# A change to a kernel

A Trainium2 kernel in Tile for eight cores. Each change is traced through the code before it is run; then its result is given, and at the end why.

## The inputs

From the reference program:

~~~python
D_MODEL = 1024
BATCH = 1
SEQ = 256
DEPTH = 2
MIX_WIDTH = D_MODEL
ATT_WIDTH = MIX_WIDTH // 2
FOURIER_WIDTH = MIX_WIDTH - ATT_WIDTH
N_HEADS = 8
HEAD_DIM = ATT_WIDTH // (2 * N_HEADS)
V_HEAD_DIM = 2 * HEAD_DIM
N_FGROUPS = 4
FGROUP_DIM = FOURIER_WIDTH // N_FGROUPS
IN_COLS = 3 * ATT_WIDTH + FOURIER_WIDTH
D_FF = ((8 * D_MODEL + 3 * 256 - 1) // (3 * 256)) * 256
Q_BLOCK = 128
LN_EPS = 1e-5
SUBLN_EPS = 1e-5
ALPHA = (2.0 * DEPTH) ** 0.25
BETA = (8.0 * DEPTH) ** -0.25
LAMBDA_STD = 0.1
DEPTH_2 = 1
N_ATTN_HEADS = 8
HEAD_DIM_2 = 64
ATTN_WIDTH = N_ATTN_HEADS * HEAD_DIM_2
N_CONV_GROUPS = 8
CONV_GROUP_DIM = 64
CONV_WIDTH = N_CONV_GROUPS * CONV_GROUP_DIM
CONV_KSIZE = 3
D_FF_2 = 2816
N_SUBLAYERS = 3
N_MOD = 3
EPS = 1e-6
FFN_RES_WEIGHT = 0.5
MIX_IN_WIDTH = 3 * CONV_WIDTH + 3 * ATTN_WIDTH + 2 * D_MODEL
_drawn_inputs = setup_float32
def setup_float32(seed=0):
    out = dict(first_inputs(seed))
    for name, value in second_inputs(seed + 1).items():
        if name != "x":
            out[name + "_2"] = value
    return out
def setup_float32(seed=0):
    import zlib
    import numpy as np
    out = dict(_drawn_inputs(seed))
    spreads = {}
    factors = {'ln_in_g': 4.515,
     'ln_in_b': 3.253,
     'lam_params': 4.548,
     'subln_g': 8.0,
     'b_f': 8.0,
     'ln1_g': 3.511,
     'ln1_b': 3.409,
     'ln2_g': 3.604,
     'ln2_b': 3.498,
     'norm1_g_2': 8.0,
     'norm2_g_2': 7.262,
     'b_merge_2': 8.0,
     'norm3_g_2': 64.0,
     'final_g_2': 7.961,
     'w_attn_out_2': 3.144}
    for name, (base, spread) in spreads.items():
        noise = np.random.default_rng([zlib.crc32(name.encode()), seed]).standard_normal(out[name].shape)
        drawn = base * np.exp(spread * noise) if base else spread * noise
        out[name] = __import__('jax').numpy.asarray(drawn.astype(out[name].dtype))
    for name, factor in factors.items():
        out[name] = (out[name] * factor).astype(out[name].dtype)
    return out
def setup_inputs():
    return {k: jnp.asarray(v).astype(jnp.bfloat16) for k, v in setup_float32(0).items()}
~~~

## The kernel

This version passes the check below. Parts that the changes do not touch are left out, as marked.

~~~python
import math
import numpy as np
import ml_dtypes
import concourse.bass as bass
from concourse import mybir
BF = mybir.dt.bfloat16
HF = mybir.dt.float16
F32 = mybir.dt.float32
I32 = mybir.dt.int32
ALU = mybir.AluOpType
ACT = mybir.ActivationFunctionType
AX = ("core_a", "core_b", "hbm")
ALPHA = 4.0 ** 0.25
NG = 2
N = 16
TG = 128
MF = [(0, 128), (128, 128), (224, 128)]
MAGIC = float(0x5F3759DF)
def input_shard_spec():
    return {
        "x": (None, AX, None),
        "w_f": (None, ("core_a", "core_b"), None, "hbm"),
# ... lines 23 to 33 left out
def _bf(a):
    return np.ascontiguousarray(np.asarray(a, np.float32).astype(ml_dtypes.bfloat16))
def _hf(a):
    return np.ascontiguousarray(np.asarray(a, np.float32).astype(np.float16))
def kernel(tc, ins, outs):
    nc = tc.nc
    out = outs[0]
    V, S, T, SY, GP = nc.vector, nc.scalar, nc.tensor, nc.sync, nc.gpsimd
    GROUPS = [list(range(8))]
# ... lines 43 to 65 left out
    with tc.sbuf_pool(name="w", bufs=1) as wp, tc.sbuf_pool(name="a", bufs=2) as ap, tc.sbuf_pool(name="a1", bufs=1) as a1, \
            tc.psum_pool(name="ps", bufs=1) as pp:
        def wt(shape, name, dt=BF):
            return wp.tile(shape, dt, name=name)
        def ps_mm(shape, dt=F32):
            return pp.tile(shape, dt, tag="mm", bufs=4, name="psmm")
        def ps_y(shape, dt=F32):
            return pp.tile(shape, dt, tag="y", bufs=2, name="psy")
        def ps_s(shape, dt=F32):
            return pp.tile(shape, dt, tag="s", bufs=2, name="pss")
        S.preload_act_table_set("natural_log_exp_and_others")
        xo = [ap.tile([N, 1024], BF, name=f"xo{j}", tag="part", bufs=2) for j in range(NG)]
# ... lines 78 to 87 left out
        ident, i32, i16, i64, iahi, ialo = (cm[:, k] for k in range(6))
# ... lines 89 to 93 left out
        wz = wt([128, 512], "wz")
# ... lines 95 to 109 left out
        win, wo, wg, wu, wd = {}, {}, {}, {}, {}
        loads = []
        def dyn(ap3, off, n):
            return ap3[:, :, bass.ds(pid * n + off, n)]
        def colsrc(t):
            return t.rearrange("(c p) f -> p c f", p=128)
        def q_load(dst, src, us):
            loads.append((dst, src, us))
# ... lines 118 to 128 left out
        def load_win(l):
            src = colsrc(ins["w_in"][l])
            q_load(win[l][0][:, :, 0:64], lambda: dyn(src, 0, 64), 0.73)
            q_load(win[l][0][:, :, 64:128], lambda: dyn(src, 1024, 64), 0.73)
            q_load(win[l][1][:], lambda: dyn(src, 512, 64), 0.73)
            for c in (0, 4):
                q_load(win[l][2][:, c:c + 4], lambda c=c: src[:, c:c + 4, bass.ds((pid // 2) * 128 + 1536, 128)], 0.73)
        def load_wo(l):
            src = ins["w_o"][l]
            q_load(wo[l][0:64, :].bitcast(BF), lambda: src[bass.ds(pid * 64, 64), :], 0.4)
            q_load(wo[l][64:128, :].bitcast(BF), lambda: src[bass.ds(pid * 64 + 512, 64), :], 0.4)
# ... lines 140 to 170 left out
        def q_prm(src, r0, n, c0=0, w=128):
            GP.dma_start(out=prow[r0:r0 + n, c0:c0 + w], in_=src)
# ... lines 173 to 209 left out
        for dst, off, n in ((wmB[:, :, 0:64], 1536, 64), (wmC[:, :, 0:64], 2048, 64),
                            (wmB[:, :, 64:128], 2560, 64), (wmC[:, :, 64:128], 0, 64),
                            (wmA[:, :, 0:64], 512, 64), (wmA[:, :, 64:128], 1024, 64),
                            (wmGa[:], 3072, 128), (wmGb[:], 4096, 128)):
            q_load(dst, lambda off=off, n=n: dyn(msrc, off, n), 0.73 if n == 64 else 1.46)
        q_load(wca[0:64], lambda: ins["w_conv_out_2"][0].rearrange("(r p) d -> p r d", p=64), 0.73)
        q_load(wca[64:128], lambda: ins["w_attn_out_2"][0].rearrange("(r p) d -> p r d", p=64), 0.73)
# ... lines 217 to 219 left out
        SYNC = mybir.DependencyInfo(mybir.DependencyClass.Sync, mybir.DependencyReason.DATA)
        def pump1(after=None):
            dst, src, us = loads[state["i"]]
            state["i"] += 1
            d = SY.dma_start(out=dst, in_=src())
            if after is not None:
                tc.add_manual_dep(d.ins, after.ins.name, SYNC, reason="pace loads")
            return us
        def pump(us, after=None):
            while us > 0 and state["i"] < len(loads):
                us -= pump1(after)
        def pump_to(n, after=None):
            while state["i"] < n:
                pump1(after)
        P = wt([128, 128], "P", F32)
        def pv(c0):
            return P[:, c0:c0 + 8]
        def bc(a):
            return a.unsqueeze(2).to_broadcast([128, 8, N])
        def bcn(a):
            return a.unsqueeze(1).to_broadcast([128, 8, N])
# ... lines 241 to 249 left out
        E = mybir.EngineType
        with tc.collective(replica_groups=GROUPS, shared_outs=shared, sems=45) as cc, \
                tc.manual_schedule(engines={E.PE, E.Activation, E.DVE, E.Pool, E.SP}):
            semi = iter(cc.sems)
            def gather(dst, src, pat):
                s = next(semi)
                inc = cc.remote_dma_broadcast_einops(dst, src, remote_sem=s, repeat=pat)
                cc.wait_inc(s, inc, acquire=[dst])
            def ag_x(i, j, xb):
                gather(Xb[i][:, :, j, :], xb.rearrange("p c n -> p (c n)"), "R p f -> S p R f")
            def ag_r(i, j, r):
                gather(Rr[i % 4][:, j], r, "R p n -> S p R n")
            def rows(i, j):
                return Rr[i % 4][:, j].rearrange("p s n -> p (s n)")
            def rs(i, j, part):
                s = next(semi)
                inc = cc.remote_dma_broadcast_einops(Rb[i][j][:], part, remote_sem=s,
                                                     rearrange="R p S f -> S p R f")
                cc.wait_inc(s, inc, acquire=[Rb[i][j][:]])
            def warm(n):
                ps = ps_mm([128, 512])
                for _ in range(n):
                    T.matmul(ps[:], lhsT=wz[:, 0:128], rhs=wz[:], start=True, stop=True)
            def sumres(res):
                ps = ps_s([128, 8, N])
                o = ps[:].rearrange("p c n -> p (c n)")
                hi, lo = (r.rearrange("p c n -> p (c n)") for r in res)
                T.matmul(o, lhsT=iahi, rhs=hi, start=True, stop=False, skip_group_check=True)
                T.matmul(o, lhsT=ialo, rhs=hi, start=False, stop=False, skip_group_check=True)
                T.matmul(o, lhsT=iahi, rhs=lo, start=False, stop=False, skip_group_check=True)
                return ps
            def sumr(i, j, st, ps=None):
                fresh = ps is None
                if fresh:
                    ps = ps_s([128, 8, N])
                o = ps[:].rearrange("p c n -> p (c n)")
                for r in range(8):
                    T.matmul(o, lhsT=st, rhs=Rb[i][j][:, r, :], start=(r == 0 and fresh), stop=(r == 7),
                             skip_group_check=True)
                return ps[:]
            def new_h():
                return ap.tile([128, 8, N], F32, name="h", bufs=6)
            def new_xb():
                return ap.tile([128, 8, N], HF, name="xb", bufs=6)
            def new_t():
                return ap.tile([128, 8, N], F32, name="hc", bufs=4)
            def tt(o, a, b, op):
                return V.tensor_tensor(o, a, b, op)
            def mean8(*srcs, tag=ps_mm):
                st = tag([128, len(srcs), N])
                for k, src in enumerate(srcs):
                    for c in range(8):
                        T.matmul(st[:, k, :], lhsT=ones, rhs=src[:, c], start=(c == 0), stop=(c == 7))
                return [st[:, k, :] for k in range(len(srcs))]
            def square(y):
                yb = ap.tile([128, 8, N], BF, name="yb1")
                S.activation(yb[:], y, ACT.Square)
                return yb
            def rinv(st, eps, k=0):
                n, w = st.shape
                r = ap.tile([n, w], F32, name="ln_r", bufs=4)
                S.activation(r[:], st, ACT.Ln, bias=eps[0:n, :])
                bias = {"bias": lnr[k][0:n, :]} if k else {}
                return r, S.activation(r[:], r[:], ACT.Exp, scale=-0.5, **bias)
            H = [None, None]
            def gpt(o, a, b, op):
                return GP.tensor_tensor(o, a, b, op)
            def split_h(j, t):
                hi, lo = new_xb(), new_xb()
                GP.tensor_copy(hi[:], t[:])
                gpt(lo[:], t[:], hi[:], ALU.subtract)
                H[j] = (hi[:], lo[:])
            def ln_first(ys, g, b, pumpB):
                ymr = []
                for j in range(NG):
                    y = ys[j]
                    yb2 = ap.tile([128, 2, 8, N], BF, name="yb2")
                    S.copy(yb2[:, 0], y)
# ... lines 328 to 331 left out
                    m2 = ap.tile([128, N], F32, name="ln_m2")
                    S.activation(m2[:], stm, ACT.Square)
                    m = ap.tile([128, N], F32, name="ln_m")
                    S.copy(m[:], stm)
                    var = ap.tile([128, N], F32, name="ln_var")
                    V.scalar_tensor_tensor(var[:], stq, 1e-5, m2[:], ALU.add, ALU.subtract)
                    r = ap.tile([128, N], F32, name="ln_r", bufs=4)
# ... lines 339 to 346 left out
                    if j == 1:
                        pump(pumpB, last)
                    ymr.append((t, xb))
                warm(6)
                for prm in prms[2:]:
                    q_prm(*prm)
                for j in range(NG):
                    t, xb = ymr[j]
                    mh, = mean8(xb[:])
                    tt(t[:], t[:], bcn(mh), ALU.subtract)
                    gpt(t[:], t[:], bc(b), ALU.add)
                    split_h(j, t)
            def ln_hop(i, st, g, bcen, pumpB, seq, fill0=None, fill1=None, cen=None, mid=(None, None)):
                res = [sumres(h) for h in H]
                if cen is not None:
                    csum(("d", cen, 0), wd[cen][0], V)
                    for k in (1, 2):
                        csum(("d", cen, k), wd[cen][k])
                if fill0:
                    fill0()
                hs = [None, None]
                def head(j):
                    y = sumr(i, j, st, res[j])
                    xb = new_xb()
                    tt(xb[:], y, bc(g), ALU.mult)
                    ag_x(i + 1, j, xb[:])
                    if mid[j]:
                        mid[j]()
                    hs[j] = [xb, new_t(), y, square(y)]
                def keep(j):
                    tt(hs[j][1][:], hs[j][2], bc(g), ALU.mult)
                def tail(j):
                    xb, t, y, yb = hs[j]
                    st, mg = mean8(yb[:], xb[:])
                    r, last = rinv(st, eps5, 5)
                    ag_r(i + 1, j, r[:])
                    if j == 1:
                        pump(pumpB, last)
                    tt(t[:], t[:], bcn(mg), ALU.subtract)
                    def post():
                        gpt(t[:], t[:], bcn(r[:]), ALU.mult)
                        gpt(t[:], t[:], bc(bcen), ALU.add)
                        split_h(j, t)
                    posts.append(post)
                posts = []
                def finish():
                    tail(1)
                    return posts
                head(0)
                head(1)
                keep(0)
                keep(1)
                if cen is not None:
                    for k in range(3):
                        csub(("d", cen, k), wd[cen][k], V)
                if fill1:
                    fill1()
                tail(0)
                if seq:
                    return finish
                return finish()
            pump_to(n_start)
            xt = [pp.tile([128, 8, N], BF, tag="s", bufs=2, name="pss") for _ in range(NG)]
            for j in range(NG):
                for c in range(8):
                    T.transpose(xt[j][:, c, :], xo[j][:, c * 128:(c + 1) * 128], cb16[0:16, 0, 0:16])
            P0 = wt([128, 16], "P0", F32)
            pt = ps_mm([128, 128], BF)
            T.transpose(pt[:, 0:16], prow0[:], cb16[0:16, 0, 0:16])
            V.tensor_copy(P0[:], pt[:, 0:16])
            ln_first([x[:] for x in xt], P0[:, 0:8], P0[:, 8:16], 11.5)
            ABt = wt([128, 2, 128], "AB", HF)
            AB = [ABt[:, l] for l in range(2)]
            neglam, subg = [wt([128, 1], f"nl{l}", F32) for l in range(2)], [wt([64, 1], f"sg{l}", F32) for l in range(2)]
            def prep_ab():
                p = ps_mm([128, 2, 2, 64])
                for l in range(2):
                    T.matmul(p[:, l, 0], lhsT=C128, rhs=wf[:, l], start=True, stop=True)
                    T.matmul(p[:, l, 1], lhsT=S128, rhs=wf[:, l], start=True, stop=True)
                return lambda: S.copy(ABt[:], p[:].rearrange("p l a b -> p l (a b)"))
            le = wt([128, 4], "le", F32)
            def prep_lam():
                lp = wt([128, 2, 2, 32], "lp", F32)
                for l in range(2):
                    V.tensor_tensor(lp[:, l], lamr[:, l, 0::2], lamr[:, l, 1::2], ALU.mult)
                ls = wt([128, 4], "ls", F32)
                V.reduce_sum(ls[:], lp[:].rearrange("p l a d -> p (l a) d"), axis=mybir.AxisListType.X)
                S.activation(le[:], ls[:], ACT.Exp)
            def prep_lam2():
                for l in range(2):
                    li = 0.8 - 0.6 * math.exp(-0.3 * l)
                    V.scalar_tensor_tensor(neglam[l][:], le[:, 2 * l + 1:2 * l + 2], -li, le[:, 2 * l:2 * l + 1], ALU.add, ALU.subtract)
            PM = wt([128, 4], "PM", F32)
            def prep_pm():
                pt = ps_mm([128, 4], BF)
                T.transpose(pt[:], prowM[:], cb16[0:4, 0, 0:4])
                V.tensor_copy(PM[:], pt[:])
                for l in range(2):
                    li = 0.8 - 0.6 * math.exp(-0.3 * l)
                    V.tensor_scalar(subg[l][:], PM[0:64, 2 + l:3 + l], 1.0 - li, None, ALU.mult)
            P16 = wt([128, 128], "P16", HF)
            P5 = wt([128, 48], "P5", F32)
            bcen = wt([128, 48], "bcen", F32)
            def prep_p():
                pt = ps_mm([128, 128], BF)
                T.transpose(pt[:], prow[:], identb)
                def copies():
                    V.tensor_copy(P[:], pt[:])
                    V.tensor_copy(P16[:], P[:])
                    V.tensor_scalar(P5[:], P[:, 16:64], 2.0 ** -5, None, ALU.mult)
                return copies
            def prep_p2():
                pm = ps_y([128, 48])
                T.matmul(pm[:], lhsT=ones, rhs=P16[:, 32:80], start=True, stop=True)
                bm = wt([128, 6], "bm", F32)
                return lambda: prep_p3(pm, bm)
            def prep_p3(pm, bm):
                V.reduce_sum(bm[:], pm[:].rearrange("p (a c) -> p a c", c=8), axis=mybir.AxisListType.X)
                V.tensor_tensor(bcen[:].rearrange("p (a c) -> p a c", c=8), P[:, 32:80].rearrange("p (a c) -> p a c", c=8),
                                bm[:].unsqueeze(2).to_broadcast([128, 6, 8]), ALU.subtract)
            def center_sum(w, acc):
                b = w.bitcast(BF)
                S.activation(b, b, ACT.Identity, accum_out=acc)
            cacc = {}
            def csum(key, w, eng=None):
                n = w.shape[0]
                cacc[key] = wt([n, 1], f"cacc{len(cacc)}", F32)
                if eng is V:
                    V.reduce_sum(cacc[key][:], w.bitcast(BF), axis=mybir.AxisListType.X)
                else:
                    center_sum(w, cacc[key][:])
            def csub(key, w, eng):
                acc, b = cacc[key][:], w.bitcast(BF)
                if eng is S:
                    S.mul(acc, acc, -1.0 / 1024)
                    S.activation(w, b, ACT.Identity, bias=acc)
                elif eng is GP:
                    GP.tensor_scalar(acc, acc, 1.0 / 1024, None, ALU.mult)
                    GP.tensor_tensor(w, b, acc.to_broadcast([w.shape[0], 1024]), ALU.subtract)
                else:
                    V.tensor_scalar(acc, acc, 1.0 / 1024, None, ALU.mult)
                    V.tensor_scalar(w, b, acc, None, ALU.subtract)
            NB = 64
            def bias_mm(pb, cols, v):
                for k, (get, n) in cols:
                    for c in range(8):
                        T.matmul(pb[0:n, k, :], lhsT=get(c), rhs=v[:, c:c + 1].to_broadcast([128, NB]), start=(c == 0), stop=(c == 7))
            Bf = {}
            def ffn_bias_steps(l, v, half):
                w = (wg, wu)[half][l]
                pb = ps_mm([128, 3, NB])
                for m, (m0, mf) in enumerate(MF):
                    bias_mm(pb, [(m, (lambda c: w[c // 2][:, c % 2, m0:m0 + mf], mf))], v)
                    yield
                B = ap.tile([128, 3], F32, name=f"Bf{half}")
                V.tensor_copy(B[:], pb[:, :, 0])
                Bf[l, half] = B
                yield
            def ffn_bias(l, v, half):
                for _ in ffn_bias_steps(l, v, half):
                    pass
            def nat(a, j):
                return a.rearrange("p (s j n) -> p s j n", s=8, j=2)[:, :, j, :]
            def proj1(ps, w, X, ncol, j):
                for c in range(8):
                    m = T.matmul(nat(ps, j), lhsT=w[:, c, 0:ncol], rhs=X[:, :, j, c * N:(c + 1) * N],
                                 start=(c == 0), stop=(c == 7))
                return m
            BANKS = ((0, 3), (3, 6), (6, 8))
            def part_mm(srcs, ws, allocs):
                ys = [al([128, c1 - c0, TG]) for al, (c0, c1) in zip(allocs, BANKS)]
                last = len(srcs) - 1
                for y, (c0, c1) in zip(ys, BANKS):
                    for m in range(len(srcs)):
                        for c in range(c0, c1):
                            T.matmul(y[:, c - c0, :], lhsT=ws[m][:, c * 128:(c + 1) * 128], rhs=srcs[m],
                                     start=(m == 0 and c == c0), stop=(m == last), skip_group_check=True)
                return ys
            def part_send(i, j, ys):
                part = ap.tile([128, 8, 8, N], HF, name="part", tag="part", bufs=2)
                for y, (c0, c1), cp in zip(ys, BANKS, (S.copy, V.tensor_copy, S.copy)):
                    last = cp(part[:, :, c0:c1, :], y[:].rearrange("p c (s n) -> p s c n", s=8))
                rs(i, j, part[:].rearrange("p s c n -> p s (c n)"))
                if j == 1:
                    pump(GAP.get(i, 0.0), last)
                return last
            GAP = {0: 0.1, 2: 0.1, 5: 0.1}
            YA, YB = (ps_y, ps_y, ps_s), (ps_mm, ps_mm, ps_mm)
            def ffn(i, l, fin=None, posts=()):
                X = Xb[i]
                lns = lnsc[1 if l == "b" else 0]
                bg = Bf[l, 0]
                def mms(ps, w, j):
                    for m, (m0, mf) in enumerate(MF):
                        for c in range(8):
                            T.matmul(ps[0:mf, m, :].rearrange("p (s n) -> p s n", s=8), lhsT=w[c // 2][:, c % 2, m0:m0 + mf],
                                     rhs=X[:, :, j, c * N:(c + 1) * N], start=(c == 0), stop=(c == 7))
                def scale_r(t, ps, j):
                    V.tensor_tensor(t[:], ps[:], rows(i, j).unsqueeze(1).to_broadcast([128, 3, TG]), ALU.mult)
                def silu1(g, j):
                    t = ap.tile([128, 3, TG], F32, name="tg")
                    gc = ap.tile([128, 3, TG], F32, name="gc")
                    scale_r(t, g, j)
                    for m in range(3):
                        V.tensor_scalar(gc[:, m], t[:, m], bg[:, m:m + 1], -40.0, ALU.add, ALU.max)
                    S.activation(gc[:], gc[:], ACT.Exp, scale=-1.0)
                    S.activation(gc[:], gc[:], ACT.Ln, bias=one1[:])
                    S.activation(gc[:], gc[:], ACT.Exp, scale=-1.0, bias=lns[:])
                    return gc, t
                def silu2(gct):
                    gc, t = gct
                    gpt(t[:], t[:], bg[:].unsqueeze(2).to_broadcast([128, 3, TG]), ALU.add)
                    for ms in (slice(0, 2), slice(2, 3)):
                        gpt(gc[:, ms], t[:, ms], gc[:, ms], ALU.mult)
                def glu(gct, u, j):
                    bu = Bf[l, 1]
                    gc, t = gct[0], ap.tile([128, 3, TG], F32, name="tu_")
                    act = ap.tile([128, 3, TG], HF, name="act")
                    scale_r(t, u, j)
                    for m in range(3):
                        V.scalar_tensor_tensor(act[:, m], t[:, m], bu[:, m:m + 1], gc[:, m], ALU.add, ALU.mult)
                    return [act[:, m, :] for m in range(3)]
                wdl = wd[l]
                gA = ps_mm([128, 3, TG])
                if l == 0:
                    ada_in()
                    csum(("o", 1), wo[1][:])
                    csub(("o", 1), wo[1][:], V)
                for p in posts:
                    p()
                mms(gA, wg[l], 0)
                if fin:
                    for p in fin():
                        p()
                cA = silu1(gA, 0)
                silu2(cA)
                gB = ps_mm([128, 3, TG])
                mms(gB, wg[l], 1)
                cB = silu1(gB, 1)
                uA = ps_mm([128, 3, TG])
                mms(uA, wu[l], 0)
                aA = glu(cA, uA, 0)
                uB = ps_mm([128, 3, TG])
                mms(uB, wu[l], 1)
                silu2(cB)
                aB = glu(cB, uB, 1)
                ysA = part_mm(aA, wdl, YA)
                part_send(i, 0, ysA)
                ysB = part_mm(aB, wdl, YB)
                part_send(i, 1, ysB)
            bt = wt([128, 80], "bt", F32)
            ca = wt([128, 8], "ca", HF)
            mo = wt([128, 9], "mo", F32)
            mod = wt([128, 9, 8], "mod", F32)
            Gm, gatem = [wt([128, 8], f"G{k}", F32) for k in range(3)], [mod[:, 3 * k + 2] for k in range(3)]
            shm = [mod[:, 3 * k] for k in range(3)]
            sh16 = wt([128, 3, 8], "sh16", HF)
            gG = [wt([128, 8], f"gG{k}", F32) for k in range(3)]
            Gs = [wt([128, 8], f"Gs{k}", F32) for k in range(3)]
            ct = wt([128, 8], "ct", F32)
            def ada_in():
                pt = ps_mm([128, 128], BF)
                T.transpose(pt[:, 0:72], brow[0:72, :], cb16[0:72, 0, 0:72])
                T.transpose(pt[:, 72:80], crow[0:8, :], cb16[0:8, 0, 0:8])
                S.copy(bt[:], pt[:, 0:80])
                V.tensor_scalar(ct[:], pt[:, 72:80], -40.0, None, ALU.max)
                S.activation(ct[:], ct[:], ACT.Exp, scale=-1.0)
                S.activation(ct[:], ct[:], ACT.Ln, bias=one1[:])
                S.activation(ct[:], ct[:], ACT.Exp, scale=-1.0)
                gpt(ca[:], ct[:], bt[:, 72:80], ALU.mult)
            def ada_mm(ms):
                pm = ps_mm([128, len(ms), NB])
                for k, m in enumerate(ms):
                    for c in range(8):
                        T.matmul(pm[:, k, :], lhsT=wada[c // 2][:, c % 2, m * 128:(m + 1) * 128],
                                 rhs=ca[:, c:c + 1].to_broadcast([128, NB]), start=(c == 0), stop=(c == 7))
                return lambda: V.tensor_copy(mo[:, ms[0]:ms[-1] + 1], pm[:, :, 0])
            def ada_out():
                V.tensor_tensor(mod[:].rearrange("p a c -> p (a c)"), Ab[:].rearrange("p r m -> p (r m)"), bt[:, 0:72], ALU.add)
                V.tensor_copy(sh16[:], mod[:, 0::3])
                V.scalar_tensor_tensor(Gm[0][:], mod[:, 1], 1.0, pv(80), ALU.add, ALU.mult)
            def ada_out2():
                for k in (1, 2):
                    V.scalar_tensor_tensor(Gm[k][:], mod[:, 3 * k + 1], 1.0, pv(80 + 8 * k), ALU.add, ALU.mult)
                for k in range(3):
                    V.tensor_scalar(Gs[k][:], Gm[k + 1][:] if k < 2 else pv(104), 2.0 ** -8, None, ALU.mult)
                for k in range(3):
                    V.tensor_tensor(gG[k][:], gatem[k], Gs[k][:], ALU.mult)
            Bm1 = wt([128, 3], "Bm1", F32)
            def mix_bias(k0, k1):
                pb = ps_mm([128, 3, NB])
                wqv, wk, wuu = win[1]
                bias_mm(pb, [(k, (lambda c, w=w: w[:, c, :], n)) for k, (w, n) in enumerate(((wk, 64), (wqv, 128), (wuu, 128)))][k0:k1],
                        P16[:, 64:72])
                if k0 == 0:
                    bmix.append(lambda: [V.tensor_copy(Bm1[0:64, 0:1], pb[0:64, 0:1, 0]), V.tensor_copy(Bm1[:, 1:2], pb[:, 1:2, 0])])
                else:
                    bmix.append(lambda: V.tensor_copy(Bm1[:, 2:3], pb[:, 2:3, 0]))
            bmix = []
            def mix1(hop, l, Bm=None, fin=None):
                X = Xb[hop]
                wqv, wk, wuu = win[l]
                pss = [[ps_y([128, 256]) for _ in range(2)], [ps_s([128, 256]) for _ in range(2)]]
                pqv, pk, pu = ps_mm([128, 256]), ps_mm([64, 256]), ps_mm([128, 256])
                qT = a1.tile([64, 256], HF, name="qT")
                kT = a1.tile([64, 256], HF, name="kT")
                vT = a1.tile([128, 256], HF, name="vT")
                uT = a1.tile([128, 256], HF, name="uT")
                tk, tq, tu = (a1.tile([n, 256], F32, name=f"t{k}") for k, n in (("k", 64), ("q", 128), ("u", 128)))
                qscale = -(32.0 ** -0.5)
                def scaled(t, ps, j):
                    V.tensor_tensor(nat(t[:], j), nat(ps[:], j), Rr[hop % 4][0:t.shape[0], j], ALU.mult)
                for f in bmix if l else ():
                    f()
                for j in range(NG):
                    proj1(pk[:], wk, X, 64, j)
                    if j == 0 and fin:
                        posts = fin()
                    proj1(pqv[:], wqv, X, 128, j)
                    if l == 1:
                        proj1(pu[:], wuu, X, 128, j)
                        scaled(tk, pk, j)
                        S.activation(nat(kT[:], j), nat(tk[:], j), ACT.Identity, bias=Bm[0:64, 0:1])
                        scaled(tq, pqv, j)
                        V.tensor_scalar(nat(qT[:], j), nat(tq[0:64], j), Bm[0:64, 1:2], qscale, ALU.add, ALU.mult)
                        scaled(tu, pu, j)
                        gpt(nat(uT[:], j), nat(tu[:], j), Bm[:, 2:3].unsqueeze(2).to_broadcast([128, 8, N]), ALU.add)
                for qb in range(2):
                    for cp in range(2):
                        T.matmul(pss[qb][cp][:], lhsT=ident, rhs=sd[:, qb, :], start=True, stop=False,
                                 skip_group_check=True)
                if l == 0:
                    proj1(pu[:], wuu, X, 128, 0)
                    S.mul(qT[:], pqv[0:64, :], qscale)
                    V.tensor_copy(kT[:], pk[:])
                    csum(("o", 0), wo[0][:])
                    prep_lam()
                else:
                    gpt(vT[64:128, :], tq[64:128], Bm[64:128, 1:2].to_broadcast([64, 256]), ALU.add)
                    for p in posts:
                        p()
                for qb in range(2):
                    for cp in range(2):
                        T.matmul(pss[qb][cp][:], lhsT=qT[32 * cp:32 * cp + 32, qb * 128:(qb + 1) * 128],
                                 rhs=kT[32 * cp:32 * cp + 32, :], start=False, stop=True, skip_group_check=True)
                if l == 0:
                    proj1(pu[:], wuu, X, 128, 1)
                mx = a1.tile([128, 4], F32, name="mx")
                sm = a1.tile([128, 4], F32, name="sm")
                e = a1.tile([128, 2, 2, 256], HF, name="e", tag="u1")
                D = a1.tile([128, 4, 128], HF, name="D", tag="u2")
                rr = a1.tile([128, 4], F32, name="rr")
# ... lines 699 to 704 left out
                if l == 0:
                    csub(("o", 0), wo[0][:], GP)
                    prep_lam2()
                else:
                    adac = ada_mm(range(0, 3))
                aT = a1.tile([128, 2, 2, 128], HF, name="aT", tag="u3")
                v = a1.tile([128, 2, 64], HF, name="v")
                uab = a1.tile([128, 2, 128], HF, name="uab")
                def pvt_mm():
                    pvt = ps_mm([128, 2, 64], HF)
                    for tb in range(2):
                        T.transpose(pvt[:, tb, :], vT[64:128, tb * 128:(tb + 1) * 128], cm[64:128, 0, 64:128])
                    return pvt
                def pf_mm():
                    pf = ps_y([128, 2, 128])
                    for tb in range(2):
                        T.matmul(pf[:, tb, :], lhsT=uT[:, tb * 128:(tb + 1) * 128], rhs=AB[l], start=True, stop=True)
                    return pf
                def pf2_mm():
                    pf2 = ps_y([128, 256])
                    k = 0
                    for ab in range(2):
                        for tb in range(2):
                            T.matmul(pf2[64:128, :], lhsT=uab[:, tb, ab * 64:(ab + 1) * 64], rhs=cs[:, 2 * ab + tb, :],
                                     start=(k == 0), stop=(k == 3))
                            k += 1
                    return pf2
                def pa_mm(pa, qb):
                    for kb in range(2):
                        for cp in range(2):
                            T.matmul(pa[:, kb, :], lhsT=e[:, qb, cp, kb * 128:(kb + 1) * 128],
                                     rhs=D[:, 2 * qb + cp, :], start=(cp == 0), stop=(cp == 1))
                def dscale(eng, k):
                    if k % 2:
                        V.tensor_scalar(D[:, k, :], ident, rr[:, k:k + 1], neglam[l][:], ALU.mult, ALU.mult)
                    elif eng is V:
                        V.tensor_scalar(D[:, k, :], ident, rr[:, k:k + 1], None, ALU.mult)
                    else:
                        S.mul(D[:, k, :], ident, rr[:, k:k + 1])
                V.reciprocal(rr[:, 0:2], sm[:, 0:2])
                dscale(V, 0)
                dscale(V, 1)
                pa0 = ps_mm([128, 2, 128])
                if l == 1:
                    pvt = pvt_mm()
                    pf = pf_mm()
                    pa_mm(pa0, 0)
                    pa1 = ps_mm([128, 2, 128])
                    adac2 = ada_mm(range(3, 6))
                    V.tensor_copy(v[:], pvt[:])
                    V.tensor_copy(uab[:], pf[:])
                else:
                    pa_mm(pa0, 0)
                    V.tensor_copy(vT[64:128, :], pqv[64:128, :])
                    V.tensor_copy(uT[:], pu[:])
                    pvt = pvt_mm()
                    pa1 = ps_mm([128, 2, 128])
                    abc = prep_ab()
                V.reciprocal(rr[:, 2:4], sm[:, 2:4])
                dscale(S, 2)
                dscale(V, 3)
                pa_mm(pa1, 1)
                if l == 0:
                    abc()
                V.tensor_copy(aT[:, 0], pa0[:])
                S.copy(aT[:, 1], pa1[:])
                if l == 0:
                    V.tensor_copy(v[:], pvt[:])
                    pf = pf_mm()
                    V.tensor_copy(uab[:], pf[:])
                else:
                    pf2 = pf2_mm()
                    adac()
                    adac2()
                af = a1.tile([128, 256], HF, name="af")
                osq = a1.tile([64, 256], BF, name="osq")
                orr = a1.tile([64, 256], F32, name="orr")
                po = ps_mm([64, 256])
                for qb in range(2):
                    for kb in range(2):
                        T.matmul(po[:, qb * 128:(qb + 1) * 128], lhsT=v[:, kb, :], rhs=aT[:, qb, kb, :],
                                 start=(kb == 0), stop=(kb == 1))
                S.activation(osq[:], po[:], ACT.Square)
                pst = ps_s([64, 256])
                T.matmul(pst[:], lhsT=cb16[0:64, 1, 0:64], rhs=osq[:], start=True, stop=True)
                if l == 0:
                    pf2 = pf2_mm()
                    prep_pm()
                    pcopy = prep_p()
                else:
                    S.activation(af[64:128, :], pf2[64:128, :], ACT.Identity, bias=PM[64:128, l:l + 1])
                    adac3 = ada_mm(range(6, 9))
                S.activation(orr[:], pst[:], ACT.Ln, scale=16.0, bias=eps5[0:64, :])
                S.activation(orr[:], orr[:], ACT.Exp, scale=-0.5)
                V.scalar_tensor_tensor(af[0:64, :], po[:], subg[l][:], orr[:], ALU.mult, ALU.mult)
                if l == 0:
                    pcopy()
                    S.activation(af[64:128, :], pf2[64:128, :], ACT.Identity, bias=PM[64:128, l:l + 1])
                else:
                    adac3()
                    gather(Ab[:], mo[:], "R p f -> S p R f")
                ysA = part_mm([nat(af[:], 0)], [wo[l][:]], YA)
                part_send(hop, 0, ysA)
                ysB = part_mm([nat(af[:], 1)], [wo[l][:]], YB)
                part_send(hop, 1, ysB)
            def ln_bias(l, half):
                ffn_bias(l, P16[:, 32 + 8 * l:40 + 8 * l], half)
            p3 = []
            mix1(0, 0)
            posts = ln_hop(0, ident, P5[:, 0:8], bcen[:, 0:8], 6.8, False, lambda: [p3.append(prep_p2()), ln_bias(0, 0)], lambda: [p3[0](), ln_bias(0, 1)], cen=0)
            ffn(1, 0, posts=posts)
            fin = ln_hop(1, i32, P5[:, 32:40], bcen[:, 32:40], 9.0, True, None, mid=(lambda: mix_bias(0, 2), lambda: mix_bias(2, 3)))
            mix1(2, 1, Bm1, fin)
            posts = ln_hop(2, ident, P5[:, 8:16], bcen[:, 8:16], 7.5, False, lambda: ln_bias(1, 0), lambda: ln_bias(1, 1), cen=1)
            ada_out()
            ffn(3, 1, posts=posts)
            HG = [None, None]
            def ln_rms_hop(i):
                res = [sumres(h) for h in H]
                ada_out2()
                gGl, bGl = wt([128, 8], "gGl", F32), wt([128, 8], "bGl", F32)
                tt(gGl[:], pv(56), Gm[0][:], ALU.mult)
# ... lines 827 to 831 left out
                def first(j):
                    y = sumr(i, j, i32, res[j])
                    next(bsu)
                    yb = square(y)
                    t, t2 = new_t(), new_t()
                    tt(t[:], y, bc(gGl[:]), ALU.mult)
                    tt(t2[:], y, bc(pv(56)), ALU.mult)
                    c[j] = dict(t=t, t2=t2, r=rinv(mean8(yb[:], tag=ps_y)[0], eps5)[0])
                def tr(j, k):
                    tt(c[j][k][:], c[j][k][:], bcn(c[j]["r"][:]), ALU.mult)
                def send(j):
                    xb = new_xb()
                    tt(xb[:], c[j]["t"][:], bc(bGl[:]), ALU.add)
                    ag_x(i + 1, j, xb[:])
                def hval(j):
                    h = new_h()
                    tt(h[:], c[j]["t2"][:], bc(pv(72)), ALU.add)
                    H[j] = h[:]
                    c[j]["q"] = square(h[:])
                def second(j):
                    r2, last = rinv(mean8(c[j]["q"][:], tag=ps_y)[0], eps6)
                    ag_r(i + 1, j, r2[:])
                    if j == 1:
                        pump(6.5, last)
                    def post():
                        HG[j] = new_h()
                        gpt(HG[j][:], H[j], bc(Gs[0][:]), ALU.mult)
                    posts.append(post)
                posts = []
                first(0)
                tr(0, "t")
# ... lines 863 to 875 left out
                def finish():
                    second(1)
                    return posts
                return finish
            fin = ln_rms_hop(3)
            def rms_hop(i, st, k, pumpB, seq, fill0=None, fill1=None):
                if fill0:
                    fill0()
                hs = [None, None]
                def head(j):
                    ps = sumr(i, j, st)
                    t, xb, h = new_t(), new_xb(), new_h()
                    tt(t[:], ps, bc(gG[k - 1][:]), ALU.mult)
                    tt(xb[:], t[:], HG[j][:], ALU.add)
                    ag_x(i + 1, j, xb[:])
                    t = new_t()
                    tt(t[:], ps, bc(gatem[k - 1]), ALU.mult)
                    tt(h[:], t[:], H[j], ALU.add)
                    H[j] = h[:]
                    hs[j] = square(h[:])
                def tail(j):
                    r, last = rinv(mean8(hs[j][:])[0], eps6, 8)
                    ag_r(i + 1, j, r[:])
                    if j == 1:
                        pump(pumpB, last)
                    h = H[j]
                    def post():
                        HG[j] = new_h()
                        gpt(HG[j][:], h, bc(Gs[k][:]), ALU.mult)
                    posts.append(post)
                posts = []
                def finish():
                    tail(1)
                    return posts
                head(0)
                head(1)
                if fill1:
                    fill1()
                tail(0)
                if seq:
# ... lines 916 to 919 left out
            def mixer_bias(ks):
                pb = ps_mm([128, 5, NB])
                ws = (wmC, wmB, wmA, wmGa, wmGb)
                bias_mm(pb, [(k, (lambda c, w=ws[k]: w[:, c, :], 128)) for k in ks], sh16[:, 1])
                if ks[0] == 0:
                    V.tensor_copy(Bm2[:, 0:3], pb[:, 0:3, 0])
                else:
                    V.tensor_tensor(Bm2[:, 3:5], pb[:, 3:5, 0], P[:, 112:114], ALU.add)
            fin = rms_hop(4, i16, 1, 6.5, True, lambda: [mixer_bias((0, 1, 2)), mixer_bias((3, 4))])
            X = Xb[5]
            pz = [ps_y([128, 128]), ps_y([128, 256])]
            T.matmul(pz[0][:], lhsT=ident, rhs=maskneg, start=True, stop=False, skip_group_check=True)
            T.matmul(pz[1][:, 128:256], lhsT=ident, rhs=maskneg, start=True, stop=False, skip_group_check=True)
            pqv, pkc, pcc = ps_mm([128, 256]), ps_mm([128, 256]), ps_mm([128, 256])
            tk, tq, tc_ = (a1.tile([128, 256], F32, name=f"t{k}") for k in ("k2", "q", "u"))
            qT = a1.tile([64, 256], HF, name="qT")
            kT = a1.tile([64, 256], HF, name="kT")
            for j in range(NG):
                proj1(pkc[:], wmC, X, 128, j)
                proj1(pqv[:], wmB, X, 128, j)
                if j == 0:
                    posts = fin()
                proj1(pcc[:], wmA, X, 128, j)
                for t, ps in ((tk, pkc), (tq, pqv), (tc_, pcc)):
                    V.tensor_tensor(nat(t[:], j), nat(ps[:], j), Rr[5 % 4][:, j], ALU.mult)
                    if t is tk:
                        S.activation(nat(kT[:], j), nat(tk[0:64], j), ACT.Identity, bias=Bm2[0:64, 0:1])
                    elif t is tq:
                        V.tensor_scalar(nat(qT[:], j), nat(tq[0:64], j), Bm2[0:64, 1:2], 0.125, ALU.add, ALU.mult)
            vT = a1.tile([128, 256], HF, name="vT")
            T.matmul(pz[1][:], lhsT=qT[:, 128:256], rhs=kT[:, :], start=False, stop=True, skip_group_check=True)
            T.matmul(pz[0][:], lhsT=qT[:, 0:128], rhs=kT[:, 0:128], start=False, stop=True, skip_group_check=True)
            V.tensor_scalar(vT[64:128, :], tq[64:128], Bm2[64:128, 1:2], None, ALU.add)
            cx = a1.tile([64, 256], F32, name="cx", tag="u2")
            S.activation(cx[:], tc_[64:128], ACT.Identity, bias=Bm2[64:128, 2:3])
            z0 = a1.tile([128, 128], F32, name="z0", tag="u0")
            z1 = a1.tile([128, 256], F32, name="z1")
            P0_ = a1.tile([128, 129], F32, name="Pp0")
            P1_ = a1.tile([128, 257], F32, name="Pp1", tag="u1")
            zz = a1.tile([128, 256], F32, name="zz", tag="u3")
# ... lines 960 to 969 left out
            vp = ap.tile([64, 258], F32, name="vp", bufs=1)
            GP.memset(vp[:, 0:2], 0.0)
            for p in posts:
                p()
            V.scalar_tensor_tensor(vp[:, 2:258], tc_[0:64], Bm2[0:64, 2:3], cx[:], ALU.add, ALU.mult)
            cb = ap.tile([64, 256], F32, name="cb", bufs=1)
# ... lines 976 to 980 left out
            yc = ap.tile([64, 256], F32, name="yc", bufs=1)
            af = a1.tile([128, 256], HF, name="af")
            aa = ap.tile([128, 384], HF, name="aa", bufs=1)
# ... lines 984 to 988 left out
            for w in (wmGa, wmGb):
                pg = ps_s([128, 256])
                for j in range(NG):
                    proj1(pg[:], w, X, 128, j)
                pgs.append(pg)
            pvt = ps_mm([128, 2, 64], HF)
            for tb in range(2):
                T.transpose(pvt[:, tb, :], vT[64:128, tb * 128:(tb + 1) * 128], cm[64:128, 0, 64:128])
            v = a1.tile([128, 2, 64], HF, name="v")
            S.copy(v[:], pvt[:])
            warm(4)
            pat1, pat0 = ps_mm([128, 256], HF), ps_mm([128, 128], HF)
            aT2 = ap.tile([128, 384], HF, name="aT2", bufs=1)
            for b in (1, 2):
# ... lines 1003 to 1013 left out
            sg = [ap.tile([128, 256], F32, name=f"sgm{k}", bufs=1) for k in range(2)]
            def gate_clamp(k):
                for j in range(NG):
                    V.tensor_tensor(nat(sg[k][:], j), nat(pgs[k][:], j), Rr[5 % 4][:, j], ALU.mult)
                V.tensor_scalar(sg[k][:], sg[k][:], Bm2[:, 3 + k:4 + k], -40.0, ALU.add, ALU.max)
# ... lines 1019 to 1028 left out
            def branch(k, p0, j):
                py = ps_mm([128, 8, N])
                for r in range(8):
                    T.matmul(py[:], lhsT=wca[p0:p0 + 64, r, :], rhs=nat(Mb[p0:p0 + 64, r, :], j), start=(r == 0), stop=(r == 7))
                mt = ap.tile([128, 8, N], F32, name=f"m{k}")
                V.tensor_tensor(mt[:], nat(sg[k][:], j), py[:], ALU.mult)
                return mt
            mbs = [branch(1, 64, j) for j in range(NG)]
            mgs = []
            for j in range(NG):
                ma = branch(0, 0, j)
                mg = ap.tile([128, 8, N], HF, name="mg")
# ... lines 1041 to 1047 left out
            def final(j):
                ps = sumr(6, j, i64)
                t, h, xf = new_t(), new_h(), ap.tile([128, N, 4, 2], HF, name="xf")
# ... lines 1051 to 1061 left out
                vc, junk = ap.tile([64, 1], F32, name="vcol"), ap.tile([64, N], F32, name="junk")
# ... lines 1063 to 1067 left out
                r = ap.tile([64, 1], F32, name="rcol")
                GP.tensor_tensor(r[:], vc[:], mhalf[0:64, :], ALU.pow)
                yield
                ot = ap.tile([64, 256], BF, name="ot")
# ... lines 1072 to 1080 left out
~~~

## The check

Each version is built for the chip and then run in the instruction-level simulator with its race detector on. The run must end, and the outputs must be finite and agree with the reference within bounds. A version can fail by a data race, a semaphore race, a deadlock, NaN or inf, wrong values, a read of memory that it has not written, or a refusal by the build. The simulator fills memory that was never written with NaN and refuses most reads of bytes that still belong to an earlier tile. Tile gives a tile its slot at its first write; tiles of one tag take their slots in the order in which the code first writes them, while other ready work may be reordered; a deadlock over slots is found when the kernel is built. The race detector takes semaphore waits and drains, with what follows from them, as order. Queue order serves between TensorE's matmuls and transposes, except in the row-tile case below; on another engine it does not order a compute instruction's write after an earlier compute instruction's read, whatever the distance. It also counts as data races, when nothing orders them, two engines on one PSUM bank and 32-partition quadrant, reads included; two matmuls from different row tiles of one tiling mode into one bank and quadrant; and two Pool instructions in which different Q7 cores both read or both write the same 16 partitions, the cores being counted from each operand's start partition. A wait on an engine's compute instruction covers its earlier compute instructions. Most reads of SBUF or PSUM bytes last written under another tensor's name are refused, padding included.

## Change 1, to the kernel above

~~~diff
--- before.py
+++ after.py
@@ -396,11 +396,11 @@
                 head(1)
                 keep(0)
                 keep(1)
+                if fill1:
+                    fill1()
                 if cen is not None:
                     for k in range(3):
                         csub(("d", cen, k), wd[cen][k], V)
-                if fill1:
-                    fill1()
                 tail(0)
                 if seq:
                     return finish
@@ -438,7 +438,7 @@
                     V.scalar_tensor_tensor(neglam[l][:], le[:, 2 * l + 1:2 * l + 2], -li, le[:, 2 * l:2 * l + 1], ALU.add, ALU.subtract)
             PM = wt([128, 4], "PM", F32)
             def prep_pm():
-                pt = ps_mm([128, 4], BF)
+                pt = ps_s([128, 4], BF)
                 T.transpose(pt[:], prowM[:], cb16[0:4, 0, 0:4])
                 V.tensor_copy(PM[:], pt[:])
                 for l in range(2):
@@ -513,9 +513,13 @@
                                  start=(c == 0), stop=(c == 7))
                 return m
             BANKS = ((0, 3), (3, 6), (6, 8))
-            def part_mm(srcs, ws, allocs):
+            def spin(o, n):
+                for _ in range(n):
+                    T.matmul(o, lhsT=wz[:, 0:o.shape[0]], rhs=wz[:, 0:o.shape[1]], start=True, stop=True, skip_group_check=True)
+            def part_mm(srcs, ws, allocs, n=0):
                 ys = [al([128, c1 - c0, TG]) for al, (c0, c1) in zip(allocs, BANKS)]
                 last = len(srcs) - 1
+                spin(ys[0][:].rearrange("p c t -> p (c t)"), n)
                 for y, (c0, c1) in zip(ys, BANKS):
                     for m in range(len(srcs)):
                         for c in range(c0, c1):
@@ -569,11 +573,12 @@
                 wdl = wd[l]
                 gA = ps_mm([128, 3, TG])
                 if l == 0:
-                    ada_in()
                     csum(("o", 1), wo[1][:])
-                    csub(("o", 1), wo[1][:], V)
+                    ada_act()
                 for p in posts:
                     p()
+                if l == 0:
+                    gpt(ca[:], ct[:], bt[:, 72:80], ALU.mult)
                 mms(gA, wg[l], 0)
                 if fin:
                     for p in fin():
@@ -583,6 +588,8 @@
                 gB = ps_mm([128, 3, TG])
                 mms(gB, wg[l], 1)
                 cB = silu1(gB, 1)
+                if l == 0:
+                    csub(("o", 1), wo[1][:], V)
                 uA = ps_mm([128, 3, TG])
                 mms(uA, wu[l], 0)
                 aA = glu(cA, uA, 0)
@@ -610,10 +617,10 @@
                 T.transpose(pt[:, 72:80], crow[0:8, :], cb16[0:8, 0, 0:8])
                 S.copy(bt[:], pt[:, 0:80])
                 V.tensor_scalar(ct[:], pt[:, 72:80], -40.0, None, ALU.max)
+            def ada_act():
                 S.activation(ct[:], ct[:], ACT.Exp, scale=-1.0)
                 S.activation(ct[:], ct[:], ACT.Ln, bias=one1[:])
                 S.activation(ct[:], ct[:], ACT.Exp, scale=-1.0)
-                gpt(ca[:], ct[:], bt[:, 72:80], ALU.mult)
             def ada_mm(ms):
                 pm = ps_mm([128, len(ms), NB])
                 for k, m in enumerate(ms):
@@ -671,12 +678,13 @@
                         V.tensor_scalar(nat(qT[:], j), nat(tq[0:64], j), Bm[0:64, 1:2], qscale, ALU.add, ALU.mult)
                         scaled(tu, pu, j)
                         gpt(nat(uT[:], j), nat(tu[:], j), Bm[:, 2:3].unsqueeze(2).to_broadcast([128, 8, N]), ALU.add)
+                if l == 0:
+                    proj1(pu[:], wuu, X, 128, 0)
                 for qb in range(2):
                     for cp in range(2):
                         T.matmul(pss[qb][cp][:], lhsT=ident, rhs=sd[:, qb, :], start=True, stop=False,
                                  skip_group_check=True)
                 if l == 0:
-                    proj1(pu[:], wuu, X, 128, 0)
                     S.mul(qT[:], pqv[0:64, :], qscale)
                     V.tensor_copy(kT[:], pk[:])
                     csum(("o", 0), wo[0][:])
@@ -745,6 +753,8 @@
                 dscale(V, 0)
                 dscale(V, 1)
                 pa0 = ps_mm([128, 2, 128])
+                if l == 0:
+                    spin(pa0[:].rearrange("p a b -> p (a b)"), 6)
                 if l == 1:
                     pvt = pvt_mm()
                     pf = pf_mm()
@@ -763,6 +773,8 @@
                 V.reciprocal(rr[:, 2:4], sm[:, 2:4])
                 dscale(S, 2)
                 dscale(V, 3)
+                if l == 0:
+                    spin(pa1[:].rearrange("p a b -> p (a b)"), 2)
                 pa_mm(pa1, 1)
                 if l == 0:
                     abc()
@@ -772,6 +784,7 @@
                     V.tensor_copy(v[:], pvt[:])
                     pf = pf_mm()
                     V.tensor_copy(uab[:], pf[:])
+                    prep_pm()
                 else:
                     pf2 = pf2_mm()
                     adac()
@@ -789,7 +802,6 @@
                 T.matmul(pst[:], lhsT=cb16[0:64, 1, 0:64], rhs=osq[:], start=True, stop=True)
                 if l == 0:
                     pf2 = pf2_mm()
-                    prep_pm()
                     pcopy = prep_p()
                 else:
                     S.activation(af[64:128, :], pf2[64:128, :], ACT.Identity, bias=PM[64:128, l:l + 1])
@@ -803,7 +815,7 @@
                 else:
                     adac3()
                     gather(Ab[:], mo[:], "R p f -> S p R f")
-                ysA = part_mm([nat(af[:], 0)], [wo[l][:]], YA)
+                ysA = part_mm([nat(af[:], 0)], [wo[l][:]], YA, 4 if l == 0 else 0)
                 part_send(hop, 0, ysA)
                 ysB = part_mm([nat(af[:], 1)], [wo[l][:]], YB)
                 part_send(hop, 1, ysB)
@@ -811,7 +823,7 @@
                 ffn_bias(l, P16[:, 32 + 8 * l:40 + 8 * l], half)
             p3 = []
             mix1(0, 0)
-            posts = ln_hop(0, ident, P5[:, 0:8], bcen[:, 0:8], 6.8, False, lambda: [p3.append(prep_p2()), ln_bias(0, 0)], lambda: [p3[0](), ln_bias(0, 1)], cen=0)
+            posts = ln_hop(0, ident, P5[:, 0:8], bcen[:, 0:8], 6.8, False, lambda: [p3.append(prep_p2()), ln_bias(0, 0)], lambda: [ln_bias(0, 1), p3[0](), ada_in()], cen=0)
             ffn(1, 0, posts=posts)
             fin = ln_hop(1, i32, P5[:, 32:40], bcen[:, 32:40], 9.0, True, None, mid=(lambda: mix_bias(0, 2), lambda: mix_bias(2, 3)))
             mix1(2, 1, Bm1, fin)
~~~

### Trace

1. The hunks in diff order.
 a. `ln_hop`: `fill1()` moves ahead of the three `csub(("d", cen, k), ..., V)`.
 b. `prep_pm`: its `pt` moves from tag "mm" (4 slots) to tag "s" (2 slots).
 c. New `spin(o, n)`; `part_mm` gains `n` and spins into `ys[0]`.
 d. `ffn`, l=0: `ada_in()` leaves, `ada_act()` follows the `csum`, and the `ca` product on Pool follows the posts.
 e. `csub(("o", 1), ..., V)` moves behind `silu1(gB, 1)`.
 f. `ada_in` is split; its three Exp/Ln/Exp steps become `ada_act`.
 g. `mix1`, l=0: `proj1(pu, ..., 0)` precedes the `sd` matmuls.
 h. Spins of 6 into `pa0` and 2 into `pa1`, l=0.
 i. `prep_pm()` moves before `po`.
 j. The first `part_mm` of l=0 gets n=4.
 k. Hop 0's `fill1` becomes `ln_bias(0, 1)`, `p3[0]()`, `ada_in()`.

2. Hunks a and k, values. `p3[0]` is `prep_p3`, which writes `bm` and `bcen` on Vector. Does any reader of `bcen` come before it? The first is `gpt(t[:], t[:], bc(bcen), ALU.add)` inside a post, created by `tail(0)`, after `fill1`. `ln_bias(0, 1)` reads `P16` and `wu[0]`, neither of which `prep_p3` or the `csub` of `wd` writes. The `csub` calls read sums made by `csum` before `fill0` and rewrite `wd[0]`, first used in `part_mm` of `ffn`. For hop 2, `fill1` is `ln_bias(1, 1)`, and the same holds. No dataflow changes.

3. Hunk k, slots. `pm` of `prep_p2` holds one of two "y" slots until `prep_p3`, now one bias pass longer. Can that block anything? Between them `sumr` uses "s" and `ffn_bias` and `mean8` use "mm", so no "y" tile is first written. The "mm" order is `pb` (fill0), `pb` (fill1), `pt` (ada), then `st` of tail(0) and tail(1), then `gA`. The fill0 `pb` is freed by its `V.tensor_copy(B[:], pb[:, :, 0])`, the fill1 one likewise, and `pt` by `S.copy(bt...)` and the Vector `tensor_scalar`. Each release stands ahead of the waiting PE write and depends only on earlier PE work. No cycle.

4. `ada_in` early: who writes `brow` and `crow`? Their loads are in left-out lines. In program order the move crosses `csub`, `tail(0)`, `tail(1)` and its `pump(6.8)`. The printed `load_win`, `load_wo` and mixer loads in the pumped list do not name either buffer. Whether an unprinted list entry does cannot be told, so no fault is established here, only a residual uncertainty.

5. `pt` in `ada_in`: `S.copy` reads columns 0:80 and Vector reads 72:80 of the same bank. Do the two reads collide? The accesses are to one tile, `pt`, and Tile's bank tracker orders two engines on one bank within a tensor, reads too; moving the block keeps that tracking. The two transposes fill disjoint even-width BF ranges (72 and 8 columns), so paired 2-byte writes land in whole words, as the Trainium skill's PSUM page requires.

6. Hunks d and f. Chain: Vector writes `ct`, then Scalar does Exp, Ln, Exp in place, then `gpt(ca[:], ct[:], bt[:, 72:80], ALU.mult)`. All three writers precede the Pool read in the program, and Tile supplies the waits. Is `ca` ready for its first reader? `ada_mm` is first called in `mix1(2, 1)`, after `ffn(1, 0)`. Pool operands are SBUF tiles starting at partition 0, so each core stays on its own 16 partitions. Pool then waits on Scalar, which waits for the `csum` of `wo[1]`; none of these needs a Pool result from after the posts, and no wait loops back.

7. Hunk e. `csum(("o", 1))` on Scalar rewrites `wo[1]` as BF with the same values and fills the accumulator; Vector's `csub` later subtracts the mean and writes HF. First use is `part_mm` in `mix1(2, 1)`. `ffn(1, 0)` itself touches only `wd[0]`, `wg[0]`, `wu[0]`. The key is still summed before it is subtracted.

8. Hunk g. `pk`, `pqv`, `pu` are first written in that order both ways, since `proj1(pu)` still follows both. Could j=1's `start` spoil j=0 of `pu`? The j=0 group has stopped after c=7; j=1 clears only has-written bits over the bank and leaves data. Its columns through `nat` are disjoint. The `pss` tiles are in other tags.

9. Hunks c, h, j, shapes. `wz` is [128, 512] BF, already used by `warm`. `pa0` and `pa1` give o = [128, 256]; `ys[0]` is [128, 3, 128], giving o = [128, 384], 1536 bytes, one bank. lhsT is `wz[:, 0:128]`. All legal, and full height, so no row-tile mix arises.

10. Do spin results leak into the sums? In `pa_mm` the kb=0, cp=0 matmul has start=True: it overwrites its 128 columns, and cp=1 adds. kb=1 does the same. In `part_mm` only c=0 has start=True; c=1 and c=2 have start=False. Per the Trainium skill on PSUM, the `first_mm` of c=0 clears bits over the whole 2 KiB bank on the written quadrants. All four quadrants are written, so c=1 and c=2 find clear bits and overwrite the spin's data. Later m does not exist, since `srcs` has one entry. Correct values.

11. Slots for the spins. At `pa0`, `pk`, `pqv`, `pu` take three "mm" slots and `pa0` the fourth; 6 spins merely write it earlier. Then `pvt`, `prep_ab`'s `p` and `pa1` reuse those of `pk`, `pqv`, `pu`, freed by the `kT`, `vT`, `uT` copies that stand before. `spin(pa1)` comes after `prep_ab`, so the first-write order `p`, `pa1` is kept. For `ys[0]` the "y" order is two `pss`, `pf`, `pf2`, `ysA[0]`, `ysA[1]`: the spin needs `pf` released, which `V.tensor_copy(uab[:], pf[:])` does, earlier than PE's `pf2`.

12. Hunks b and i. The "s" order in l=0 becomes `pss[1][0]`, `pss[1][1]`, `pt`, `pst`, `ysA[2]`. Both `pss` tiles have to be consumed by the softmax before `sm[:, 2:4]` is used, which precedes this point; the reads lie in left-out lines, but `e` for qb=1 feeds `pa_mm(pa1, 1)` earlier. `pt` is freed by `V.tensor_copy(PM[:], pt[:])`, then `pst` and `ysA[2]` follow. `PM` and `subg` are written before `af` reads them. A BF transpose of 4 columns is an even count. "mm" loses one tenant.

13. Forecast. The riskiest visible access is the four spins into `ys[0]`, closed by `start=(m == 0 and c == c0)` clearing the bank. The unseen loads of `brow` and `crow` are the remaining doubt. No printed line leads to a failure, so a pass is expected.

Verdict before the run: it passes the check (chance of passing: 86 in 100).

### Result

The version passed the check.

## Why change 1 passed

A near version read memory that it had not written, or went out of bounds:

~~~text
concourse.bass_interp.WorkerFailure: Worker process crashed during simulation: 1 (exit code 1), 2 (exit code 1), 3 (exit code 1), 4 (exit code 1), 5 (exit code 1), 6 (exit code 1), 7 (exit code 1), 8 (exit code 1)
Worker 1 raised RuntimeError: Attempt to read data for sbuf tensor PM_415 (id: 126) accessed memory that's uninitialized
(The other workers' errors are in this exception's `raised`, and on stderr.)
~~~

From that version to this one:

~~~diff
--- before.py
+++ after.py
@@ -764,5 +764,4 @@
                     V.tensor_copy(v[:], pvt[:])
                     V.tensor_copy(uab[:], pf[:])
-                    prep_pm()
                 else:
                     pa_mm(pa0, 0)
@@ -786,4 +785,5 @@
                     pf = pf_mm()
                     V.tensor_copy(uab[:], pf[:])
+                    prep_pm()
                 else:
                     pf2 = pf2_mm()
~~~

The break that the near version shows lies in the placing of the moved `prep_pm()`, the only printed writer of `PM` (`V.tensor_copy(PM[:], pt[:])`) and of `subg`. The pass over l=0 reads both: `V.scalar_tensor_tensor(af[0:64, :], po[:], subg[l][:], ...)` and the Scalar step with `bias=PM[64:128, l:l + 1]`.

In this version the call stands in the `if l == 0:` branch after `V.tensor_copy(uab[:], pf[:])`, so `mix1(0, 0)` writes both tiles before those reads, and `mix1(2, 1)` finds them filled.

The near version had the call after the similar `V.tensor_copy(uab[:], pf[:])` of the `if l == 1:` branch. There `mix1(0, 0)` never runs it, and its `bias=PM[...]` read met unwritten bytes: the message names `PM_415` and "uninitialized". The message names only the tensor, but that Scalar bias read is the only printed read of `PM` that runs before `prep_pm()` there. The rule comes from the check: a version can fail by a read of memory that it has not written.

The tag change holds too: in l=0 the "s" order is `pss[1][0]`, `pss[1][1]`, `pt`, `pst`, `ysA[2]`, and `pt` is freed by the copy into `PM`. The spins leave no residue: `start=(m == 0 and c == c0)` and `start=(cp == 0)` overwrite or clear, as the Trainium skill's PSUM page describes.

The trace in hindsight. Step 12 decided it, with "`PM` and `subg` are written before `af` reads them", and it put `pt` into the l=0 order; it did not spell out that the branch of the call is what guards this. One detail of step 3 is off: it sets `mean8` between `prep_p2` and `prep_p3`, while `mean8` runs in `tail`, after `fill1`; since it writes only "mm" there, the conclusion of the step stands. Step 4 rested on the unprinted loads of `brow` and `crow`, and step 12 partly on the unprinted softmax reads of `pss`; the pass settles both for the simulator, while the chip is not run.

To carry over. When a one-time setup call moves inside a function run once per layer, check which branch it lands in and that this branch runs in the first pass that reads its tiles.
